# A change to a kernel

A Trainium2 kernel in Tile. Each change is traced through the code before it is run; then its result is given, and at the end why.

## The inputs

From the reference program:

~~~python
D_MODEL = 1024
BATCH = 1
SEQ = 512
DEPTH = 1
HEAD_DIM = 64
A_HEADS = 8
A_KV_HEADS = 2
A_WINDOW = 128
B_HEADS = 8
B_KV_GROUPS = 2
CMP_BLOCK = 32
CMP_STRIDE = 16
CMP_HIDDEN = 256
SLC_BLOCK = 64
SLC_TOPK = 16
NSA_WINDOW = 512
NUM_BUCKETS = 32
MAX_DISTANCE = 128
D_FF = 2816
CONV_WIDTH = 3
Q_BLOCK = 128
EPS = 1e-6
NEG = -1e30
BIG = 1e30
A_Q_DIM = A_HEADS * HEAD_DIM
A_KV_DIM = A_KV_HEADS * HEAD_DIM
B_Q_DIM = B_HEADS * HEAD_DIM
B_KV_DIM = B_KV_GROUPS * HEAD_DIM
B_GATE_DIM = 3 * B_HEADS
IN_SPLITS = (A_Q_DIM, A_KV_DIM, A_KV_DIM, B_Q_DIM, B_KV_DIM, B_KV_DIM, B_KV_DIM, B_KV_DIM, B_KV_DIM, B_KV_DIM, B_GATE_DIM, D_MODEL, D_MODEL)
IN_DIM = sum(IN_SPLITS)
IN_OFFSETS = tuple(int(o) for o in np.cumsum(IN_SPLITS)[:-1])
kernel_name = 'hybrid_swa_nsa_convffn'
_drawn_inputs = setup_inputs
def setup_inputs(seed: int = 0) -> dict:
    key = jax.random.key(seed)
    ks = jax.random.split(key, 20)
    f32 = jnp.float32
    def nrm(k, shape, scale):
        return jax.random.normal(k, shape, f32) * scale
    L, D = DEPTH, D_MODEL
    cmp_in = CMP_BLOCK * HEAD_DIM
    return {
        'x': nrm(ks[0], (BATCH, SEQ, D), 1.0),
        'norm_mix': 1.0 + nrm(ks[1], (L, D), 0.02),
        'w_in': nrm(ks[2], (L, D, IN_DIM), D ** -0.5),
        'attn_sinks': nrm(ks[3], (L, A_HEADS), 0.5),
        'cmp_pos_k': nrm(ks[4], (L, CMP_BLOCK, HEAD_DIM), 0.1),
        'cmp_w1_k': nrm(ks[5], (L, cmp_in, CMP_HIDDEN), cmp_in ** -0.5),
        'cmp_w2_k': nrm(ks[6], (L, CMP_HIDDEN, HEAD_DIM), CMP_HIDDEN ** -0.5),
        'cmp_pos_v': nrm(ks[7], (L, CMP_BLOCK, HEAD_DIM), 0.1),
        'cmp_w1_v': nrm(ks[8], (L, cmp_in, CMP_HIDDEN), cmp_in ** -0.5),
        'cmp_w2_v': nrm(ks[9], (L, CMP_HIDDEN, HEAD_DIM), CMP_HIDDEN ** -0.5),
        'w_up_a': nrm(ks[10], (L, A_Q_DIM, D), A_Q_DIM ** -0.5),
        'w_up_b': nrm(ks[11], (L, B_Q_DIM, D), B_Q_DIM ** -0.5),
        'w_out': nrm(ks[12], (L, D, D), D ** -0.5),
        'norm_ffn': 1.0 + nrm(ks[13], (L, D), 0.02),
        'w_ffn_in': nrm(ks[14], (L, D, 2 * D_FF), D ** -0.5),
        'conv_w': nrm(ks[15], (L, CONV_WIDTH, 2 * D_FF), CONV_WIDTH ** -0.5),
        'conv_b': nrm(ks[16], (L, 2 * D_FF), 0.01),
        'w_ffn_out': nrm(ks[17], (L, D_FF, D), D_FF ** -0.5),
        'rel_bias_table': nrm(ks[18], (NUM_BUCKETS, A_HEADS + B_HEADS), 0.5),
        'norm_final': 1.0 + nrm(ks[19], (D,), 0.02),
    }
def setup_inputs(seed=0):
    import zlib
    import numpy as np
    out = dict(_drawn_inputs(seed))
    spreads = {}
    factors = {'norm_mix': 8.0,
     'attn_sinks': 51.86,
     'cmp_pos_k': 8.0,
     'cmp_pos_v': 10.525,
     'norm_ffn': 3.65,
     'conv_b': 7.658,
     'norm_final': 8.065}
    for name, (base, spread) in spreads.items():
        noise = np.random.default_rng([zlib.crc32(name.encode()), seed]).standard_normal(out[name].shape)
        drawn = base * np.exp(spread * noise) if base else spread * noise
        out[name] = __import__('jax').numpy.asarray(drawn.astype(out[name].dtype))
    for name, factor in factors.items():
        out[name] = (out[name] * factor).astype(out[name].dtype)
    return out
~~~

## The kernel

This version passes the check below. Parts that the changes do not touch are left out, as marked.

~~~python
import numpy as np
import concourse.bass as bass
import concourse.tile as tile
from concourse import mybir
from concourse.masks import make_identity
F32 = mybir.dt.float32
F32R = mybir.dt.float32r
AF = mybir.ActivationFunctionType
ALU = mybir.AluOpType
PSUM = bass.MemoryType.PSUM
P = 128
S = 512
D = 1024
NT = 4
KD = D // P
FF = 2816
NF = FF // P
EPS = 1e-6
HUGE = 3.0e38
COPIES = 32
AORD = 'ka qa0 qa1 kc qa2 h00 qa3 h01 vc h02 ksl h10 qb0 h11 h03 h12 qb1 h13 kw'
GORD = 'ga0 ga1 ga2 ga3 qb2 ga4 qb3 ga5 ga6 ga7 gb6 gb4 gb5 gb7 gb1 gb2 gb3 gb0 u0 u1 u2 u3'
POOLJ = set('ga0 ga1 ga2 ga3 ga4 ga5 ga6 ga7 gb0 gb1 gb2 gb3 gb4 gb6 gb7 h00 h02 h10 h12 h13 ka kc ksl qa2 qa3 qb0 qb1 qb2'.split())
U1J = (0, 1, 2)
WOP = (3, 4, 5, 6, 7)
RATIO = (1.6, 0.34, 1.5, 1.69)
HPJ = 24
BORD = ((3, 2, 1, 0), (1, 3, 2, 0))
FIRST = '''
# ... lines 30 to 35 left out
NPA, NPB = (1, 2, 3), (2, 3)
BANKS = dict(mm=2, sc=2, pt=3, o=1)
SPLIT, CUT = 3, 256
RAW = 3
BLK = {}
for _n, _c in [("kc", 1280), ("vc", 1408), ("ka", 512), ("qa0", 0), ("qa1", 128), ("qa2", 256), ("qa3", 384),
               ("ksl", 1536), ("kw", 1792), ("qb0", 768), ("qb1", 896), ("qb2", 1024), ("qb3", 1152)]:
    BLK[_n] = (len(BLK), _c)
for _i in range(8):
    BLK[f"ga{_i}"] = (len(BLK), 2072 + 128 * _i)
for _i in range(8):
    BLK[f"gb{_i}"] = (len(BLK), 3096 + 128 * _i)
NV = 408
ZW = 640
ZA = 384
def hybrid(tc, x, wv, wblk, w1, w2, wua, wub, wout, wfi, wfo, nmix, nffn, nfin, sinks, par, table, onehot, out):
    nc = tc.nc
    V, A, G = nc.vector, nc.scalar, nc.gpsimd
    T = nc.tensor
    def bc(ap, n):
        return bass.AP(tensor=ap.tensor, offset=ap.offset, ap=[[0, P], [1, n]])
    import contextlib
    es = contextlib.ExitStack()
    with es:
        C = es.enter_context(tc.tile_pool(name="const", bufs=1))
        SM = es.enter_context(tc.tile_pool(name="small", bufs=4))
        SL = es.enter_context(tc.tile_pool(name="slots", bufs=1))
        WR = es.enter_context(tc.tile_pool(name="wring", bufs=3))
        ea = contextlib.ExitStack()
        AT = ea.enter_context(tc.tile_pool(name="attn", bufs=2))
        PS = es.enter_context(tc.tile_pool(name="psum", bufs=2, space=PSUM))
        DR = es.enter_context(tc.tile_pool(name="scratch", bufs=1, space=bass.MemoryType.DRAM))
        def slot(i, shape, dt, name):
            return SL.tile(shape, dt, tag=f"s{i}", name=name)
        def bank(tag, name):
            return PS.tile([P, 512], F32, tag=tag, name=name, bufs=BANKS[tag])
        f = lambda t: t.bitcast(F32)
        def split(hi, lo, src, eng=None):
            A.copy(hi, src)
            step = 256 if eng is G else 1 << 20
            n = hi.shape[-1]
            for c in range(0, n, step):
                sl = (slice(None),) * (len(hi.shape) - 1) + (slice(c, min(c + step, n)),)
                (eng or V).tensor_tensor(lo[sl], src[sl], f(hi)[sl], op=ALU.subtract)
        def weight(src, name, eng=None):
            raw = WR.tile([P, 1024], F32, tag="raw", name=f"raw_{name}", bufs=RAW)
            nc.sync.dma_start(raw, src)
            hl = WR.tile([P, 2, 1024], F32R, tag="hl", name=f"hl_{name}", bufs=3)
            split(hl[:, 0], hl[:, 1], raw, eng)
            return hl
        def three(ps, wh, wl, xh, xl, start, stop):
            T.matmul(ps, wh, xh, start=start, stop=False)
            T.matmul(ps, wh, xl, start=False, stop=False)
            T.matmul(ps, wl, xh, start=False, stop=stop)
        x01 = slot(4, [P, 2, D], F32, "x01")
        x23 = slot(5, [P, 2, D], F32, "x23")
        xt = [(x01, x23)[t // 2][:, t % 2] for t in range(NT)]
        halves = [slice(0, 512), slice(512, 1024)]
        gx = slot(6, [33, D + 256 + 16], F32, "gx")
        grow, tab = gx[:1, :D], gx[:, D + 256 :]
        tabc = gx[:, D : D + 256].rearrange("p (b c h) -> p b c h", b=2, h=8)
        gr = slot(14, [1, 2, D], F32R, "gr")
        og = slot(15, [P, 2, ZA + ZW], F32, "og")
        oh, gsb = og[:33, 0], og[:, 1]
        nsink = SM.tile([P, 8], F32, tag="n8", name="nsink", bufs=1)
        wvr = [slot(7 + h, [P, 4, NV], F32, f"wvr{h}") for h in range(2)]
        wvh = [slot(9 + h, [P, 4, NV], F32R, f"wvh{h}") for h in range(2)]
        wvl = [slot(11 + h, [P, 4, NV], F32R, f"wvl{h}") for h in range(2)]
        warm = C.tile([P, 2], F32, name="warm")
        mhalf = warm[:, 1:2]
        ident = C.tile([P, P], F32, name="ident")
        prm = C.tile([P, par.shape[1]], F32, name="prm")
        cw = lambda tap, blk: prm[:, tap * 44 + blk : tap * 44 + blk + 1]
        cb = lambda blk: prm[:, 132 + blk : 133 + blk]
        pos = [prm[:, 176:192], prm[:, 192:208]]
        valid0 = prm[:, 208:209]
        def rstd_of(ssq, name):
            r = SM.tile([P, 1], F32, tag="rstd", bufs=3, name=f"rstd_{name}")
            V.tensor_scalar(r, ssq, 1.0 / D, EPS, op0=ALU.mult, op1=ALU.add)
            G.tensor_tensor(r, r, mhalf, op=ALU.pow)
            return r
        def transposed(h, dsth, dstl, t, kh, name):
            pt = bank("pt", f"tp_{name}_{t}_{kh}")
            for k in range(4):
                T.transpose(pt[:, k * P : (k + 1) * P], h[:, (4 * kh + k) * P : (4 * kh + k + 1) * P], ident)
            pv = pt.rearrange("p (k q) -> p k q", k=4)
            split(dsth[kh][:, :, t * P : (t + 1) * P], dstl[kh][:, :, t * P : (t + 1) * P], pv)
# ... lines 123 to 126 left out
        VB = slot(13, [P, NT, 4, P], F32R, "VB")
        gate = C.tile([P, NT, 3, 8], F32, name="gate")
        VA = slot(16, [P, NT, 2, P], F32R, "VA")
        one = VA.rearrange("p t n d -> p (t n d)")[:, :512]
        junk = WR.tile([P, D], F32, tag="raw", name="junk", bufs=RAW)
        first = FIRST.split()
        st, ps_v, tp_x, out_v = {}, {}, {}, {}
        pgs = ((0, ZA, 0), (ZA, ZA + 512, 1), (ZA + 512, ZA + ZW, 1))
        def wv_of(w, h, c):
            return w[h][:, 2 * c : 2 * c + 2]
        def busy(n):
            for i in range(n):
                T.matmul(bank("mm", "idle"), one[:, :P], one, start=True, stop=True)
        def out_of(t):
            if t not in out_v:
                ps = ps_v[t][:, 0:384].rearrange("p (n d) -> p n d", d=64)
                out_v[t] = ps[:, 0:2], ps[:, 2:6], SM.tile([P, 24], F32, tag="eg", name=f"eg{t}", bufs=2)
            return out_v[t]
        def do(u):
# ... lines 146 to 156 left out
            elif what in ("sq", "sqa", "sqb"):
                t = n[0]
                if t not in st:
                    st[t] = [SM.tile([P, c], F32, tag=g, bufs=3, name=f"{g}x_{t}") for g, c in (("s2", 2), ("ssq", 1), ("rstd", 1))]
# ... lines 161 to 212 left out
            elif what == "pg":
                V.tensor_copy(tabc, tab.rearrange("p (b h) -> p b h", b=2)[:, :, None].to_broadcast([33, 2, 16, 8]))
                for i, (c0, c1, b) in enumerate(pgs):
                    pgs_t.append(bank("pt", f"pg{c0}"))
                    T.matmul(pgs_t[i][:, : c1 - c0], tabc[:, b].rearrange("p c h -> p (c h)"), oh[:, c0:c1], start=True, stop=True)
            elif what == "pgc":
                for i, (c0, c1, b) in enumerate(pgs):
                    A.copy(gsb[:, c0:c1], pgs_t[i][:, : c1 - c0])
            else:
                raise ValueError(u)
        xlast, pgs_t = [None, None], []
        with tc.manual_schedule():
            V.memset(f(one), 1.0)
            V.memset(warm[:, 0:1], 0.0)
            V.memset(mhalf, -0.5)
            make_identity(nc, ident)
            G.memset(tab, 1.0)
            nc.scalar.dma_start(grow, nmix)
            A.activation(warm[:, 0:1], warm[:, 0:1], AF.Exp)
            for h in range(2):
                nc.sync.dma_start(xt[0][:, halves[h]], x[0:P, halves[h]])
            for h in range(2):
                for c in range(2):
                    nc.sync.dma_start(wv_of(wvr, h, c), wv[h][:, 2 * c : 2 * c + 2])
                if h == 0:
                    nc.sync.dma_start(xt[1], x[P : 2 * P])
            for t in range(2, NT):
                nc.sync.dma_start(xt[t], x[t * P : (t + 1) * P])
            nc.sync.dma_start(tab[:32], table)
            nc.sync.dma_start(oh, onehot)
            nc.sync.dma_start(prm, par)
            nc.sync.dma_start(nsink, bc(sinks, 8))
            gam = [bank("sc", f"gam{h}") for h in range(2)]
            for u in first:
                do(u)
        jobs, done = [], set()
        def proj_job(name, evac, tag="mm"):
            def run(hl):
                ps = bank(tag, f"p_{name}")
                for k in range(KD):
                    sl = slice(k * P, (k + 1) * P)
                    three(ps, hl[:, 0, sl], hl[:, 1, sl], xh(k), xl(k), k == 0, k == KD - 1)
                    yield 0.64
                evac(ps)
            jobs.append((name, lambda: weight(wblk[BLK[name][0]], name, G if name in POOLJ else None), run))
        def hp(on=True):
            return tc.high_priority() if on else contextlib.nullcontext()
        def filler():
            with tc.issue_after(xlast[0].ins), tc.issue_after(xlast[1].ins):
                i, nxt = 0, jobs[0][1]()
            while nxt is not None:
                name, _, run = jobs[i]
                cur, nxt, i = nxt, None, i + 1
                if i < len(jobs):
                    with hp(i >= HPJ), tc.issue_after(xlast[0].ins), tc.issue_after(xlast[1].ins):
                        nxt = jobs[i][1]()
                yield from run(cur)
                done.add(name)
                yield 0.0
        budget = [0.0]
        fl = []
        def fill(us):
            budget[0] += us
            while budget[0] > 0 and fl:
                try:
                    budget[0] -= next(fl[0])
                except StopIteration:
                    fl.clear()
        def need(*names):
            while not done.issuperset(names):
                next(fl[0])
        cx = slot(14, [P, 2016], F32, "cx")
        X = cx[:, :992].rearrange("p (s c) -> p s c", s=16)
        acc1 = [cx[:, 992 + 256 * i : 1248 + 256 * i] for i in range(2)]
        w2r = cx[:, 1504:].rearrange("p (i k c d) -> p i k c d", i=2, k=2, c=2)
        VC = C.tile([32, 2, P], F32R, name="VC")
        VZ = C.tile([P, 4, P], F32R, name="VZ")
        G.memset(f(VZ), 0.0)
        NC = 31
        XX = {}
        def blocks_of(i):
            def evac(ps):
                XX[i] = slot((11, 8)[i], [P, 16, P], F32R, f"XX{i}")
                for c in (62, 126):
                    G.memset(f(XX[i])[:, :, c : c + 2], 0.0)
                for g in range(2):
                    src = ps[64 * g : 64 * g + 64].rearrange("p (c s) -> p s c", s=16)
                    for lp in range(2):
                        for jh in range(2):
                            V.tensor_tensor(
                                X[64 * lp : 64 * lp + 64, 8 * jh : 8 * jh + 8, 31 * g : 31 * g + 31],
                                src[:, lp::2, jh : jh + NC],
                                pos[i][64 * lp : 64 * lp + 64, 8 * jh : 8 * jh + 8, None].to_broadcast([64, 8, NC]),
                                op=ALU.add,
                            )
                split(XX[i][:, :, 0:62], XX[i][:, :, 64:126], X)
            return evac
        def h1_job(i, b):
            def run(hl):
                hl = hl.rearrange("p l (j n) -> p l j n", j=4)
                ph = bank("mm", f"h1_{i}{b}")
                for jj in range(4):
                    for l in range(2):
                        T.matmul(ph[:, :256], XX[i][:, 4 * b + jj], hl[:, l, jj], start=(jj == 0 and l == 0), stop=(jj == 3 and l == 1))
                yield 0.86
                ac = acc1[i]
                if b == 0:
                    A.copy(ac, ph[:, :256])
                else:
                    V.tensor_tensor(ac, ac, ph[:, :256], op=ALU.add)
                if b < 3:
                    return
                hb = AT.tile([62, 256], F32, tag="P", name=f"hb{i}", bufs=8)
                hp = AT.tile([62, 256], F32, tag="P", name=f"hp{i}", bufs=8)
                u = AT.tile([62, 256], F32, tag="P", name=f"u{i}", bufs=8)
                A.copy(hb, ac[64:126])
                V.tensor_tensor(hp, ac[0:62], hb, op=ALU.add)
                A.activation(u, hp, AF.Square)
                V.tensor_scalar(u, u, 0.044715, 1.0, op0=ALU.mult, op1=ALU.add)
                V.tensor_tensor(u, u, hp, op=ALU.mult)
                A.activation(hb, u, AF.Tanh, scale=0.7978845608028654)
                V.scalar_tensor_tensor(hb, hb, 1.0, hp, op0=ALU.add, op1=ALU.mult)
                pt = bank("sc", f"hT{i}")
                for k in range(2):
                    T.transpose(pt[:, 64 * k : 64 * k + 62], hb[:, k * P : (k + 1) * P], ident[:62, :62])
                hT = AT.tile([P, 2, 62], F32, tag="P", name=f"hT_{i}", bufs=8)
                A.mul(hT, pt[:, :128].rearrange("p (k c) -> p k c", k=2)[:, :, :62], 0.5)
                pk = bank("sc", f"cmp_{i}")
                if i == 0:
                    for k in range(2):
                        T.matmul(pk[:, :62], w2r[:, 0, k].rearrange("p c d -> p (c d)"), hT[:, k], start=(k == 0), stop=(k == 1))
                    pv = pk[:, :62].rearrange("p (g c) -> p g c", g=2)
                    ks = KS()
                    G.memset(f(ks)[:, :, :, NC:32], 0.0)
                    split(ks[:, :, 0, :NC], ks[:, :, 1, :NC], pv)
                else:
                    for g in range(2):
                        for k in range(2):
                            T.matmul(pk[:NC, 64 * g : 64 * g + 64], hT[:, k, 31 * g : 31 * g + 31], w2r[:, 1, k, 0], start=(k == 0), stop=(k == 1))
                    pv = pk[:NC, :128].rearrange("p (g d) -> p g d", g=2)
                    split(VC[:NC, :, 0:64], VC[:NC, :, 64:128], pv)
            jobs.append((f"h1_{i}{b}", lambda: weight(w1[i, b], f"w1_{i}_{b}", G if f"h{i}{b}" in POOLJ else None), run))
        def keys(tile_, c0=0):
            def evac(ps):
                for g in range(2):
                    src = ps[64 * g : 64 * g + 64]
                    if c0 is None:
                        src = src.rearrange("p (b k) -> p b k", b=NT)
                        hi, lo = tile_()[:, g, 0, :, 2:], tile_()[:, g, 1, :, 2:]
                    else:
                        hi, lo = tile_()[:, g, 0, c0 : c0 + S], tile_()[:, g, 1, c0 : c0 + S]
                    A.copy(hi[0:64], src)
                    A.copy(hi[64:128], src)
                    V.tensor_tensor(lo[0:64], src, f(hi)[0:64], op=ALU.subtract)
                    V.tensor_tensor(lo[64:128], src, f(hi)[0:64], op=ALU.subtract)
            return evac
        def queries(tile_, r0):
            def evac(ps):
                for c in range(2):
                    a, b = slice(64 * c, 64 * c + 64), slice(64 - 64 * c, 128 - 64 * c)
                    hi = tile_()[a, r0 + c]
                    A.mul(hi, ps[a], -0.125)
                    V.scalar_tensor_tensor(tile_()[b, r0 + c], ps[a], -0.125, f(hi), op0=ALU.mult, op1=ALU.subtract)
            return evac
        made = {}
        def lazy(name, i, shape, dt=F32R):
            def get():
                if name not in made:
                    made[name] = slot(i, shape, dt, name)
                return made[name]
            return get
        def ka():
            if "KA" not in made:
                made["KA"] = slot(6, [P, 2112], F32R, "KA")[:, :2080].rearrange("p (g l b k) -> p g l b k", g=2, l=2, b=NT)
                G.memset(f(made["KA"])[:, :, :, :, 0:2], 0.0)
            return made["KA"]
        KA = ka
        KS = lazy("KS", 7, [P, 2, 2, 32 + S])
        KW = lazy("KW", 8, [P, 2, 2, S])
        QA = [lazy(f"QA{g}", 4 + g, [P, 4, S]) for g in range(2)]
        QB = [lazy(f"QB{g}", (9, 6)[g], [P, 4, S]) for g in range(2)]
        YA = [lazy(f"YA{g}", (12, 15)[g], [P, 2, 2, S]) for g in range(2)]
        YB = [lazy(f"YB{g}", (14, 9)[g], [P, 2, 2, S]) for g in range(2)]
        GA = [lazy(f"GA{h}", 4 + h, [P, 4, S], F32) for h in range(2)]
        GB = [lazy(f"GB{h}", (11, 16)[h], [P, 4, S], F32) for h in range(2)]
        def gates(Gt, m):
            return lambda ps: A.copy(Gt[m // 4]()[:, m % 4], ps)
        evacs = dict(kc=blocks_of(0), vc=blocks_of(1), ka=keys(KA, None), ksl=keys(KS, 32), kw=keys(KW),
                     qa0=queries(QA[0], 0), qa1=queries(QA[0], 2), qa2=queries(QA[1], 0), qa3=queries(QA[1], 2),
                     qb0=queries(QB[0], 0), qb1=queries(QB[0], 2))
        for nm in AORD.split():
            if nm[0] == "h":
                h1_job(int(nm[1]), int(nm[2]))
            else:
                proj_job(nm, evacs[nm])
        sig, last_exp, last_y = [None], [None], [None]
        def gates_a():
            if not sig[0]:
                need(*(f"ga{m}" for m in range(8)))
                with tc.issue_after(last_exp[0].ins):
                    for h in range(2):
                        sig[0] = A.activation(GA[h](), GA[h](), AF.Sigmoid)
        def exp(*a, **k):
            with tc.issue_after(sig[0].ins) if sig[0] else contextlib.nullcontext():
                last_exp[0] = A.activation(a[0], a[1], AF.Exp, **k)
        def up_job(mp):
            def run(hl):
                gates_a()
                for mm in range(2):
                    m = 2 * mp + mm
                    ps = bank("mm", f"up0_{m}")
                    for k in range(4):
                        sl = slice((mm * 4 + k) * P, (mm * 4 + k + 1) * P)
                        y = YA[k // 2]()[:, k % 2]
                        three(ps, hl[:, 0, sl], hl[:, 1, sl], y[:, 0], y[:, 1], k == 0, k == 3)
                        yield 0.64
                    gt = GA[m // 4]()[:, m % 4]
                    V.tensor_tensor(gt, gt, ps, op=ALU.mult)
            jobs.append((f"u{mp}", lambda: weight(wua[mp], f"up0_{mp}", G), run))
        for nm in GORD.split():
            if nm[0] == "u":
                up_job(int(nm[1]))
            elif nm[0] == "q":
                proj_job(nm, queries(QB[1], 2 * (int(nm[2]) - 2)))
            else:
                proj_job(nm, gates(GA if nm[1] == "a" else GB, int(nm[2])))
        fl.append(filler())
        need(AORD.split()[0])
        for i in range(2):
            for c in range(2):
                nc.sync.dma_start(w2r[:, i, :, c], w2[i].rearrange("(k p) d -> p k d", p=P))
        gdr = DR.tile([COPIES, 8, ZA + ZW], F32, name="gdr")
        rows = gdr.rearrange("(u c) h z -> u (c h) z", u=2)
        for u in range(2):
            nc.sync.dma_start(rows[u], gsb)
        gd = gdr[:, :, :]
        def toeplitz(dst, h0, nh, col, n):
            w = ZA + ZW
            for p0 in range(0, P, COPIES):
                nc.sync.dma_start(
                    dst[p0 : p0 + COPIES],
                    bass.AP(tensor=gd.tensor, offset=gd.offset + h0 * w + col + 127 - p0,
                            ap=[[8 * w - 1, COPIES], [w, nh], [1, n]]),
                )
        TA = slot(10, [P, 2112], F32, "TA")[:, :2064].rearrange("p (h y) -> p h y", h=8)
        V.tensor_scalar(TA[:, :, P], nsink, -1.0, None, op0=ALU.mult)
        V.memset(TA[:, :, P + 1], 1e30)
        toeplitz(TA[:, :, :P], 0, 8, 0, P)
        toeplitz(TA[:, :, P + 2 :], 0, 8, P, P)
        def scores(ptile, Q, r, b, Kt, g, c0, n, Tt, h, y0, nm, cmp=None):
            ps = bank("sc", "scores")
            q = Q[:, r, b * P : (b + 1) * P]
            lo = 32 if cmp else 0
            T.matmul(ps[:, : lo + n], q, Kt[:, g, 0, c0 - lo : c0 + n], start=True, stop=False)
            T.matmul(ps[:, : lo + n], q, Kt[:, g, 1, c0 - lo : c0 + n], start=False, stop=True)
            if cmp:
                cmp(ps)
                ps = ps[:, lo:]
            V.tensor_tensor_reduce(ptile[:, :n], ps[:, :n], Tt[:, h, y0 : y0 + n], 1.0, HUGE, ALU.add, ALU.min, nm)
            return 2 * max(0.107, n * 0.00042)
        def probs_T(srcs, n, kslice):
            pt = bank("pt", "pT")
            for r in range(4):
                T.transpose(pt[:n, r * P : (r + 1) * P], srcs[r][:, kslice], ident)
            ph = AT.tile([P, 512], F32R, tag="pth", name="pth")
            pl = AT.tile([P, 512], F32R, tag="ptl", name="ptl")
            split(ph[:n], pl[:n], pt[:n])
            return ph, pl
        def o_out(po, dst, b):
            tmp = AT.tile([64, 512], F32, tag="otmp", name="otmp", bufs=1)
            A.copy(tmp, po[64:128])
            y = AT.tile([P, 2, P], F32, tag="oy", name="oy")
            t4 = tmp.rearrange("p (a c q) -> p a c q", a=2, c=2)
            p4 = po[0:64].rearrange("p (a c q) -> p a c q", a=2, c=2)
            for c in range(2):
                V.tensor_tensor(y[64 * c : 64 * c + 64], p4[:, :, c], t4[:, :, c], op=ALU.add)
            sl = slice(b * P, (b + 1) * P)
            last_y[0] = A.copy(dst[:, :, 0, sl], y)
            V.tensor_tensor(dst[:, :, 1, sl], y, f(dst[:, :, 0, sl]), op=ALU.subtract)
        def unit_a(b, g):
# ... lines 493 to 495 left out
            def s1():
                nm = SM.tile([P, 4], F32, tag="nma", name="nma", bufs=2)
                sm = SM.tile([P, 4], F32, tag="sma", name="sma", bufs=2)
                pr = []
                for r in range(4):
                    p = AT.tile([P, 512], F32, tag="P", name="Pa", bufs=8)
# ... lines 502 to 531 left out
        def unit_b(b, g, br, st):
# ... lines 533 to 535 left out
            def s1():
                Q, Tt = QB[g](), TB[g]
                nm = SM.tile([P, 4], F32, tag="nmb", name="nmb", bufs=2)
                sm = SM.tile([P, 4], F32, tag="smb", name="smb", bufs=2)
# ... lines 540 to 542 left out
                if br == 1:
                    nc_, sc_ = (SM.tile([P, 4], F32, tag=t_, name=t_, bufs=2) for t_ in ("nmc", "smc"))
                    pcs = mine["pcs"] = AT.tile([P, 4, 32], F32, tag="pcs", name="pcs")
                    pv = pcs[:, :, :ncmp]
                    G.memset(pcs[:, :, ncmp:], 0.0)
                def cmp_max(r, src):
                    V.tensor_tensor_reduce(pcs[:, r, :ncmp], src, Tt[:, r, ys], 1.0, HUGE, ALU.add, ALU.min, nc_[:, r : r + 1])
                def cmp_soft():
                    V.tensor_tensor(pv, pv, nc_[:, :, None].to_broadcast([P, 4, ncmp]), op=ALU.subtract)
                    exp(pv, pv, scale=-1.0)
                    V.tensor_reduce(sc_, pv, axis=mybir.AxisListType.X, op=ALU.add)
                    V.reciprocal(sc_, sc_)
                    V.tensor_tensor(sc_, sc_, gate[:, b, 0, 4 * g : 4 * g + 4], op=ALU.mult)
                    V.tensor_tensor(pv, pv, sc_[:, :, None].to_broadcast([P, 4, ncmp]), op=ALU.mult)
# ... lines 557 to 567 left out
                for r in range(4):
                    p = AT.tile([P, 512], F32, tag="P", name="Pb", bufs=8)
# ... lines 570 to 580 left out
            def cmp_T():
                pt = bank("pt", "pcT")
                T.transpose(pt[:, :P], mine["pcs"].rearrange("p r c -> p (r c)"), ident)
                ph = AT.tile([P, 512], F32R, tag="pth", name="pch")
                pl = AT.tile([P, 512], F32R, tag="ptl", name="pcl")
                split(ph[:, :P], pl[:, :P], pt[:, :P])
                return ph[:, :P], pl[:, :P]
            def s2():
# ... lines 589 to 603 left out
                for i in range(len(todo) + 1):
# ... lines 605 to 613 left out
                    prev = cur
                    yield 0.86
                if br == 2:
                    o_out(po, YB[g](), b)
                yield 0.0
            return s1, s2
        pend = [None]
        def step(gen, ratio):
            if gen is None:
                return False
            try:
                fill(next(gen) * RATIO[ratio])
                return True
            except StopIteration:
                return False
        def run_unit(unit, ratio):
            g1 = unit[0]() if unit else None
            g2 = pend[0][1]() if pend[0] else None
            while True:
                a = step(g1, ratio)
                b = step(g2, ratio)
                if not (a or b):
                    break
            pend[0] = unit
        need("ka", "qa0", "qa1")
        for b in range(NT):
            run_unit(unit_a(b, 0), 0)
        need("qa2", "qa3")
        for b in range(NT):
            run_unit(unit_a(b, 1), 1)
        TB = []
        for g in range(2):
            TB.append(slot((11, 10)[g], [P, 4, 512], F32, f"TB{g}"))
            toeplitz(TB[g], 4 * g, 4, ZA, 512)
            if g:
                gates_a()
            need(*(("ksl", "qb0", "qb1", "kw", "h1_03", "h1_13"), ("qb2", "qb3"))[g])
            for r in range(4):
                A.copy(VZ[32 * r : 32 * r + NC, r], f(VC)[:NC, g])
            for b in BORD[g]:
# ... lines 654 to 656 left out
        run_unit(None, 3)
        if fl:
            need(*GORD.split())
        GA, GB = [t() for t in GA], [t() for t in GB]
        YA, YB = [t() for t in YA], [t() for t in YB]
        ea.close()
        AT = es.enter_context(tc.tile_pool(name="ffn", bufs=2))
        tags = [t_ for i in range(4) for t_ in ("mm", "pt", "sc", "o") if BANKS[t_] > i]
        cyc = [0]
        def dense(name):
            cyc[0] += 1
            return bank(tags[cyc[0] % 8], name)
        with tc.issue_after(last_y[0].ins):
            for m in range(8):
                A.activation(GB[m // 4][:, m % 4], GB[m // 4][:, m % 4], AF.Sigmoid)
        MH = [slot(7 + h, [P, 4, S], F32R, f"MH{h}") for h in range(2)]
        ML = [slot((13, 6)[h], [P, 4, S], F32R, f"ML{h}") for h in range(2)]
        for mp in range(4):
            hl = weight(wub[mp], f"up1_{mp}", G if mp in U1J else None)
            for mm in range(2):
                m = 2 * mp + mm
                ps = dense(f"up1_{m}")
                for k in range(4):
                    sl = slice((mm * 4 + k) * P, (mm * 4 + k + 1) * P)
                    y = YB[k // 2][:, k % 2]
                    three(ps, hl[:, 0, sl], hl[:, 1, sl], y[:, 0], y[:, 1], k == 0, k == 3)
                gt = GB[m // 4][:, m % 4]
                V.tensor_tensor(gt, gt, ps, op=ALU.mult)
                V.tensor_tensor(gt, gt, GA[m // 4][:, m % 4], op=ALU.add)
                split(MH[m // 4][:, m % 4], ML[m // 4][:, m % 4], gt)
        NS = slot(12, [P, D], F32, "nffn")
        nc.sync.dma_start(NS, bc(nffn, D))
        X1 = [slot((14, 15)[h], [P, 2, D], F32, f"X1_{h}") for h in range(2)]
        x1 = [X1[t // 2][:, t % 2] for t in range(NT)]
        for t in range(NT):
            nc.sync.dma_start(x1[t], x[t * P : (t + 1) * P])
        hls = []
        for k in range(KD):
            weng = G if k in WOP else None
            if k < 3:
                hl = weight(wout[k], f"wout{k}", weng)
            else:
                raw = WR.tile([P, 1024], F32, tag="raw", name=f"raw_wo{k}", bufs=RAW)
                nc.sync.dma_start(raw, wout[k])
                hl = slot((10, 0, 1, 2, 3)[k - 3], [P, 2, 1024], F32R, f"hl_wo{k}")
                split(hl[:, 0], hl[:, 1], raw, weng)
            hls.append(hl)
        hTh = [slot(4 + h, [P, 4, S], F32R, f"hTh{h}") for h in range(2)]
        hTl = [slot((9, 16)[h], [P, 4, S], F32R, f"hTl{h}") for h in range(2)]
        for t in range(NT):
            acc = [bank(("mm", "sc", "o", "mm", "sc")[(2 * t + h) % 5], f"wo{t}{h}") for h in range(2)]
            for h in range(2):
                for k in range(KD):
# ... lines 710 to 712 left out
            s2 = SM.tile([P, 2], F32, tag="s2", bufs=3, name=f"s2_{t}")
            for h in range(2):
                sl = slice(h * 512, (h + 1) * 512)
                V.tensor_tensor(x1[t][:, sl], x1[t][:, sl], acc[h], op=ALU.add)
                junk = AT.tile([P, D], F32, tag="junk", name=f"junk2{t}{h}", bufs=1)
                A.activation(junk[:, :512], x1[t][:, sl], AF.Square, accum_out=s2[:, h : h + 1])
            ssq = SM.tile([P, 1], F32, tag="ssq", bufs=3, name=f"ssq2_{t}")
            V.tensor_tensor(ssq, s2[:, 0:1], s2[:, 1:2], op=ALU.add)
            r = rstd_of(ssq, f"n2_{t}")
            hn = AT.tile([P, D], F32, tag="hn", name=f"hn{t}", bufs=1)
# ... lines 723 to 726 left out
        AH = [slot(slots_h[i], [P, 4, S], F32R, f"AH{i}") for i in range(6)]
        AL = [slot(slots_l[i], [P, 4, S], F32R, f"AL{i}") for i in range(4)]
        AL += [AT.tile([P, (4, 2)[i], S], F32R, name=f"ALx{i}", bufs=1) for i in range(2)]
        for i in range(NF):
            cv = []
            for half in range(2):
# ... lines 733 to 735 left out
                for c0, c1 in ((0, CUT), (CUT, 512)) if 2 * i + half < SPLIT else ((0, 512),):
                    for k in range(KD):
                        sl = slice(k * P, (k + 1) * P)
                        three(ps[:, c0:c1], hl[:, 0, sl], hl[:, 1, sl], hTh[k // 4][:, k % 4, c0:c1], hTl[k // 4][:, k % 4, c0:c1],
                              k == 0, k == KD - 1)
                c = AT.tile([P, S], F32, tag=f"cv{half}", name=f"cv{blk}")
                A.activation(c, ps, AF.Identity, scale=cw(2, blk), bias=cb(blk))
                V.scalar_tensor_tensor(c[:, 1:], ps[:, : S - 1], cw(1, blk), c[:, 1:], op0=ALU.mult, op1=ALU.add)
                V.scalar_tensor_tensor(c[:, 2:], ps[:, : S - 2], cw(0, blk), c[:, 2:], op0=ALU.mult, op1=ALU.add)
                cv.append(c)
            A.activation(cv[1], cv[1], AF.Silu)
            V.tensor_tensor(cv[0], cv[0], cv[1], op=ALU.mult)
            split(AH[i // 4][:, i % 4], AL[i // 4][:, i % 4], cv[0])
        NFN = slot(4, [P, D], F32, "nfin")
        nc.sync.dma_start(NFN, bc(nfin, D))
        s3 = SM.tile([P, 8], F32, tag="n8", name="s3", bufs=1)
        s2s = [s3[:, 2 * t : 2 * t + 2] for t in range(NT)]
        def fo_mm(po, t, hl, kk, k):
            ah = AH[k // 4][:, k % 4, t * P : (t + 1) * P]
            al = AL[k // 4][:, k % 4, t * P : (t + 1) * P]
            wh, wl = hl[:, 0, kk * 512 : (kk + 1) * 512], hl[:, 1, kk * 512 : (kk + 1) * 512]
            T.matmul(po[t], ah, wh, start=(k == 0), stop=False)
            T.matmul(po[t], ah, wl, start=False, stop=False)
            T.matmul(po[t], al, wh, start=False, stop=(k == NF - 1))
        for h in range(2):
            po = [dense(f"fo{h}{t}") for t in range(NT)]
# ... lines 762 to 770 left out
            for t in range(NT):
# ... lines 772 to 774 left out
                junk = AT.tile([P, D], F32, tag="junk", name=f"junk3{t}{h}", bufs=1)
# ... lines 776 to 784 left out
                for c in range(2):
                    sl = slice(512 + 256 * c, 768 + 256 * c)
                    V.tensor_tensor(xo[:, sl], xo[:, sl], po[t][:, 256 * c : 256 * c + 256], op=ALU.add)
                    sc = SM.tile([P, 1], F32, tag="ssq", bufs=3, name=f"ssq3_{t}{c}")
                    A.activation(junk[:, sl], xo[:, sl], AF.Square, accum_out=sc)
                    V.scalar_tensor_tensor(ms, sc, 1.0 / D, ms, op0=ALU.mult, op1=ALU.add)
                r = SM.tile([P, 1], F32, tag="rstd", bufs=3, name=f"rstd_n3_{t}")
                G.tensor_tensor(r, ms, mhalf, op=ALU.pow)
                V.scalar_tensor_tensor(xo[:, 512:], xo[:, 512:], r, NFN[:, 512:], op0=ALU.mult, op1=ALU.mult)
                A.mul(xo[:, :512], xo[:, :512], r)
                for c in (1, 0):
                    nc.sync.dma_start(out[t * P : (t + 1) * P, halves[c]], xo[:, halves[c]])
def _bucket(d):
    import math
    d = np.maximum(d, 0)
    big = 16 + (np.log(np.maximum(d, 1).astype(np.float32) / np.float32(16)) / math.log(8.0) * 16).astype(np.int32)
    return np.where(d < 16, d, np.minimum(big, 31))
def _onehot():
    oh = np.zeros((33, ZA + ZW), np.float32)
    for c0, dist, hi in ((0, 255 - np.arange(ZA), 128), (ZA, 511 - np.arange(ZW), 1 << 30)):
        b = _bucket(dist)
        oh[b, c0 + np.arange(len(dist))] = -1.0
        oh[32, c0 : c0 + len(dist)] = np.where((dist < 0) | (dist >= hi), 1e30, 0.0)
    return oh
# ... lines 809 to 821 left out
    par = np.concatenate([cols44(n(conv_w)[0]), cols44(n(conv_b)[0]), posr(cmp_pos_k), posr(cmp_pos_v),
                          (np.arange(P) >= 31).astype(np.float32)[:, None]], axis=1)
# ... lines 824 to 827 left out
        wv=c(wvc.reshape(2, 4, P, NV).transpose(0, 2, 1, 3)),
        wblk=kblk(cols, KD),
        w1=c(w1s).reshape(2, 4, P, 1024),
        w2=c(np.stack([n(cmp_w2_k)[0], n(cmp_w2_v)[0]])),
        wua=up(n(w_up_a)[0]), wub=up(n(w_up_b)[0]),
        wout=c(n(w_out)[0]).reshape(KD, P, D),
        wfi=c(np.stack([fib[:NF], fib[NF:]], axis=1)).reshape(2 * NF, P, 1024),
        wfo=c(fo).reshape(2, NF // 2, P, 1024),
        nmix=c(n(norm_mix)), nffn=c(n(norm_ffn)), nfin=c(n(norm_final))[None],
        sinks=c(n(attn_sinks)), par=c(par), table=c(n(rel_bias_table)), onehot=_onehot(),
    )
def kernel(**inputs):
# ... lines 840 to 844 left out
    for name, a in _layout(**inputs).items():
        arrays[f"in_{name}_dram"] = a
        args[name] = nc.dram_tensor(f"in_{name}_dram", a.shape, mybir.dt.from_np(a.dtype), kind="ExternalInput").ap()
    out = nc.dram_tensor("out_0_dram", (S, D), F32, kind="ExternalOutput").ap()
# ... lines 849 to 853 left out
~~~

## The check

Each version is built for the chip and then run in the instruction-level simulator with its race detector on. The run must end, and the outputs must be finite and agree with the reference within bounds. A version can fail by a data race, a semaphore race, a deadlock, NaN or inf, wrong values, a read of memory that it has not written, or a refusal by the build. The simulator fills memory that was never written with NaN and refuses most reads of bytes that still belong to an earlier tile. Tile gives a tile its slot at its first write; tiles of one tag take their slots in the order in which the code first writes them, while other ready work may be reordered; a deadlock over slots is found when the kernel is built. The race detector takes semaphore waits and drains, with what follows from them, as order. Queue order serves between TensorE's matmuls and transposes, except in the row-tile case below; on another engine it does not order a compute instruction's write after an earlier compute instruction's read, whatever the distance. It also counts as data races, when nothing orders them, two engines on one PSUM bank and 32-partition quadrant, reads included; two matmuls from different row tiles of one tiling mode into one bank and quadrant; and two Pool instructions in which different Q7 cores both read or both write the same 16 partitions, the cores being counted from each operand's start partition. A wait on an engine's compute instruction covers its earlier compute instructions. Most reads of SBUF or PSUM bytes last written under another tensor's name are refused, padding included.

## Change 1, to the kernel above

~~~diff
--- before.py
+++ after.py
@@ -48,22 +48,75 @@
 NV = 408
 ZW = 640
 ZA = 384
+def order_of(n):
+    return range(n)
+class Later:
+    def __init__(self, make):
+        self.make, self.made = make, None
+    def now(self):
+        if self.made is None:
+            self.made = self.make()
+        return self.made
+    def __getitem__(self, at):
+        return Later(lambda: self.now()[at])
+    def rearrange(self, *a, **k):
+        return Later(lambda: self.now().rearrange(*a, **k))
+    def bitcast(self, dt):
+        return Later(lambda: self.now().bitcast(dt))
+    def to_broadcast(self, shape):
+        return Later(lambda: self.now().to_broadcast(shape))
+def now(a):
+    return a.now() if isinstance(a, Later) else a
+class Steps:
+    def __init__(self):
+        self.steps, self.writing, self.cuts, self.result = [], True, True, {}
+    def cut(self):
+        self.cuts = True
+    def engine(self, real):
+        return Engine(self, real)
+    def pool(self, real):
+        return Pool(self, real)
+    def add(self, real, name, a, k):
+        if self.cuts or real is not self.merging or self.steps[-1][0] is not real:
+            self.steps.append((real, []))
+            self.cuts = False
+        self.steps[-1][1].append((name, a, k))
+        return len(self.steps) - 1
+    def issue(self, i):
+        real, calls = self.steps[i]
+        for name, a, k in calls:
+            self.result[i] = getattr(real, name)(*(now(v) for v in a), **{n: now(v) for n, v in k.items()})
+class Engine:
+    def __init__(self, rec, real):
+        self.rec, self.real = rec, real
+    def __getattr__(self, name):
+        if not self.rec.writing:
+            return getattr(self.real, name)
+        return lambda *a, **k: self.rec.add(self.real, name, a, k)
+class Pool:
+    def __init__(self, rec, real):
+        self.rec, self.real = rec, real
+    def tile(self, *a, **k):
+        if not self.rec.writing:
+            return self.real.tile(*a, **k)
+        return Later(lambda: self.real.tile(*a, **k))
 def hybrid(tc, x, wv, wblk, w1, w2, wua, wub, wout, wfi, wfo, nmix, nffn, nfin, sinks, par, table, onehot, out):
     nc = tc.nc
-    V, A, G = nc.vector, nc.scalar, nc.gpsimd
-    T = nc.tensor
+    rec = Steps()
+    rec.merging = nc.tensor
+    V, A, G, T, Q = (rec.engine(e) for e in (nc.vector, nc.scalar, nc.gpsimd, nc.tensor, nc.sync))
     def bc(ap, n):
         return bass.AP(tensor=ap.tensor, offset=ap.offset, ap=[[0, P], [1, n]])
     import contextlib
     es = contextlib.ExitStack()
     with es:
         C = es.enter_context(tc.tile_pool(name="const", bufs=1))
-        SM = es.enter_context(tc.tile_pool(name="small", bufs=4))
-        SL = es.enter_context(tc.tile_pool(name="slots", bufs=1))
-        WR = es.enter_context(tc.tile_pool(name="wring", bufs=3))
+        SM = rec.pool(es.enter_context(tc.tile_pool(name="small", bufs=4)))
+        SL = rec.pool(es.enter_context(tc.tile_pool(name="slots", bufs=1)))
+        WR = rec.pool(es.enter_context(tc.tile_pool(name="wring", bufs=3)))
         ea = contextlib.ExitStack()
-        AT = ea.enter_context(tc.tile_pool(name="attn", bufs=2))
-        PS = es.enter_context(tc.tile_pool(name="psum", bufs=2, space=PSUM))
+        AT = rec.pool(ea.enter_context(tc.tile_pool(name="attn", bufs=2)))
+        PS = rec.pool(es.enter_context(tc.tile_pool(name="psum", bufs=2, space=PSUM)))
         DR = es.enter_context(tc.tile_pool(name="scratch", bufs=1, space=bass.MemoryType.DRAM))
         def slot(i, shape, dt, name):
             return SL.tile(shape, dt, tag=f"s{i}", name=name)
@@ -72,14 +125,15 @@
         f = lambda t: t.bitcast(F32)
         def split(hi, lo, src, eng=None):
             A.copy(hi, src)
-            step = 256 if eng is G else 1 << 20
-            n = hi.shape[-1]
-            for c in range(0, n, step):
-                sl = (slice(None),) * (len(hi.shape) - 1) + (slice(c, min(c + step, n)),)
-                (eng or V).tensor_tensor(lo[sl], src[sl], f(hi)[sl], op=ALU.subtract)
+            if eng is None:
+                V.tensor_tensor(lo, src, f(hi), op=ALU.subtract)
+                return
+            for c in range(0, 1024, 256):
+                sl = slice(c, c + 256)
+                eng.tensor_tensor(lo[:, sl], src[:, sl], f(hi)[:, sl], op=ALU.subtract)
         def weight(src, name, eng=None):
             raw = WR.tile([P, 1024], F32, tag="raw", name=f"raw_{name}", bufs=RAW)
-            nc.sync.dma_start(raw, src)
+            Q.dma_start(raw, src)
             hl = WR.tile([P, 2, 1024], F32R, tag="hl", name=f"hl_{name}", bufs=3)
             split(hl[:, 0], hl[:, 1], raw, eng)
             return hl
@@ -104,6 +158,7 @@
         warm = C.tile([P, 2], F32, name="warm")
         mhalf = warm[:, 1:2]
         ident = C.tile([P, P], F32, name="ident")
+        make_identity(nc, ident)
         prm = C.tile([P, par.shape[1]], F32, name="prm")
         cw = lambda tap, blk: prm[:, tap * 44 + blk : tap * 44 + blk + 1]
         cb = lambda blk: prm[:, 132 + blk : 133 + blk]
@@ -221,30 +276,29 @@
             else:
                 raise ValueError(u)
         xlast, pgs_t = [None, None], []
-        with tc.manual_schedule():
-            V.memset(f(one), 1.0)
-            V.memset(warm[:, 0:1], 0.0)
-            V.memset(mhalf, -0.5)
-            make_identity(nc, ident)
-            G.memset(tab, 1.0)
-            nc.scalar.dma_start(grow, nmix)
-            A.activation(warm[:, 0:1], warm[:, 0:1], AF.Exp)
-            for h in range(2):
-                nc.sync.dma_start(xt[0][:, halves[h]], x[0:P, halves[h]])
-            for h in range(2):
-                for c in range(2):
-                    nc.sync.dma_start(wv_of(wvr, h, c), wv[h][:, 2 * c : 2 * c + 2])
-                if h == 0:
-                    nc.sync.dma_start(xt[1], x[P : 2 * P])
-            for t in range(2, NT):
-                nc.sync.dma_start(xt[t], x[t * P : (t + 1) * P])
-            nc.sync.dma_start(tab[:32], table)
-            nc.sync.dma_start(oh, onehot)
-            nc.sync.dma_start(prm, par)
-            nc.sync.dma_start(nsink, bc(sinks, 8))
-            gam = [bank("sc", f"gam{h}") for h in range(2)]
-            for u in first:
-                do(u)
+        V.memset(f(one), 1.0)
+        V.memset(warm[:, 0:1], 0.0)
+        V.memset(mhalf, -0.5)
+        G.memset(tab, 1.0)
+        A.dma_start(grow, nmix)
+        A.activation(warm[:, 0:1], warm[:, 0:1], AF.Exp)
+        for h in range(2):
+            Q.dma_start(xt[0][:, halves[h]], x[0:P, halves[h]])
+        for h in range(2):
+            for c in range(2):
+                Q.dma_start(wv_of(wvr, h, c), wv[h][:, 2 * c : 2 * c + 2])
+            if h == 0:
+                Q.dma_start(xt[1], x[P : 2 * P])
+        for t in range(2, NT):
+            Q.dma_start(xt[t], x[t * P : (t + 1) * P])
+        Q.dma_start(tab[:32], table)
+        Q.dma_start(oh, onehot)
+        Q.dma_start(prm, par)
+        Q.dma_start(nsink, bc(sinks, 8))
+        gam = [bank("sc", f"gam{h}") for h in range(2)]
+        for u in first:
+            do(u)
+            rec.cut()
         jobs, done = [], set()
         def proj_job(name, evac, tag="mm"):
             def run(hl):
@@ -255,17 +309,13 @@
                     yield 0.64
                 evac(ps)
             jobs.append((name, lambda: weight(wblk[BLK[name][0]], name, G if name in POOLJ else None), run))
-        def hp(on=True):
-            return tc.high_priority() if on else contextlib.nullcontext()
         def filler():
-            with tc.issue_after(xlast[0].ins), tc.issue_after(xlast[1].ins):
-                i, nxt = 0, jobs[0][1]()
+            i, nxt = 0, jobs[0][1]()
             while nxt is not None:
                 name, _, run = jobs[i]
                 cur, nxt, i = nxt, None, i + 1
                 if i < len(jobs):
-                    with hp(i >= HPJ), tc.issue_after(xlast[0].ins), tc.issue_after(xlast[1].ins):
-                        nxt = jobs[i][1]()
+                    nxt = jobs[i][1]()
                 yield from run(cur)
                 done.add(name)
                 yield 0.0
@@ -275,12 +325,15 @@
             budget[0] += us
             while budget[0] > 0 and fl:
                 try:
+                    rec.cut()
                     budget[0] -= next(fl[0])
+                    rec.cut()
                 except StopIteration:
                     fl.clear()
         def need(*names):
             while not done.issuperset(names):
                 next(fl[0])
+                rec.cut()
         cx = slot(14, [P, 2016], F32, "cx")
         X = cx[:, :992].rearrange("p (s c) -> p s c", s=16)
         acc1 = [cx[:, 992 + 256 * i : 1248 + 256 * i] for i in range(2)]
@@ -314,7 +367,9 @@
                 for jj in range(4):
                     for l in range(2):
                         T.matmul(ph[:, :256], XX[i][:, 4 * b + jj], hl[:, l, jj], start=(jj == 0 and l == 0), stop=(jj == 3 and l == 1))
-                yield 0.86
+                    if jj == 1:
+                        yield 0.43
+                yield 0.43
                 ac = acc1[i]
                 if b == 0:
                     A.copy(ac, ph[:, :256])
@@ -405,16 +460,14 @@
                 h1_job(int(nm[1]), int(nm[2]))
             else:
                 proj_job(nm, evacs[nm])
-        sig, last_exp, last_y = [None], [None], [None]
+        sig, last_y = [None], [None]
         def gates_a():
             if not sig[0]:
                 need(*(f"ga{m}" for m in range(8)))
-                with tc.issue_after(last_exp[0].ins):
-                    for h in range(2):
-                        sig[0] = A.activation(GA[h](), GA[h](), AF.Sigmoid)
+                for h in range(2):
+                    sig[0] = A.activation(GA[h](), GA[h](), AF.Sigmoid)
         def exp(*a, **k):
-            with tc.issue_after(sig[0].ins) if sig[0] else contextlib.nullcontext():
-                last_exp[0] = A.activation(a[0], a[1], AF.Exp, **k)
+            A.activation(a[0], a[1], AF.Exp, **k)
         def up_job(mp):
             def run(hl):
                 gates_a()
@@ -440,16 +493,16 @@
         need(AORD.split()[0])
         for i in range(2):
             for c in range(2):
-                nc.sync.dma_start(w2r[:, i, :, c], w2[i].rearrange("(k p) d -> p k d", p=P))
+                Q.dma_start(w2r[:, i, :, c], w2[i].rearrange("(k p) d -> p k d", p=P))
         gdr = DR.tile([COPIES, 8, ZA + ZW], F32, name="gdr")
         rows = gdr.rearrange("(u c) h z -> u (c h) z", u=2)
         for u in range(2):
-            nc.sync.dma_start(rows[u], gsb)
+            Q.dma_start(rows[u], gsb)
         gd = gdr[:, :, :]
         def toeplitz(dst, h0, nh, col, n):
             w = ZA + ZW
             for p0 in range(0, P, COPIES):
-                nc.sync.dma_start(
+                Q.dma_start(
                     dst[p0 : p0 + COPIES],
                     bass.AP(tensor=gd.tensor, offset=gd.offset + h0 * w + col + 127 - p0,
                             ap=[[8 * w - 1, COPIES], [w, nh], [1, n]]),
@@ -622,7 +675,9 @@
             if gen is None:
                 return False
             try:
-                fill(next(gen) * RATIO[ratio])
+                us = next(gen)
+                rec.cut()
+                fill(us * RATIO[ratio])
                 return True
             except StopIteration:
                 return False
@@ -644,10 +699,10 @@
         TB = []
         for g in range(2):
             TB.append(slot((11, 10)[g], [P, 4, 512], F32, f"TB{g}"))
+            need(*(("ksl", "qb0", "qb1", "kw", "h1_03", "h1_13"), ("qb2", "qb3"))[g])
             toeplitz(TB[g], 4 * g, 4, ZA, 512)
             if g:
                 gates_a()
-            need(*(("ksl", "qb0", "qb1", "kw", "h1_03", "h1_13"), ("qb2", "qb3"))[g])
             for r in range(4):
                 A.copy(VZ[32 * r : 32 * r + NC, r], f(VC)[:NC, g])
             for b in BORD[g]:
@@ -657,8 +712,12 @@
         run_unit(None, 3)
         if fl:
             need(*GORD.split())
-        GA, GB = [t() for t in GA], [t() for t in GB]
-        YA, YB = [t() for t in YA], [t() for t in YB]
+        with tc.manual_schedule():
+            for i in order_of(len(rec.steps)):
+                rec.issue(i)
+        rec.writing = False
+        GA, GB = [now(t()) for t in GA], [now(t()) for t in GB]
+        YA, YB = [now(t()) for t in YA], [now(t()) for t in YB]
         ea.close()
         AT = es.enter_context(tc.tile_pool(name="ffn", bufs=2))
         tags = [t_ for i in range(4) for t_ in ("mm", "pt", "sc", "o") if BANKS[t_] > i]
@@ -666,7 +725,7 @@
         def dense(name):
             cyc[0] += 1
             return bank(tags[cyc[0] % 8], name)
-        with tc.issue_after(last_y[0].ins):
+        with tc.issue_after(rec.result[last_y[0]].ins):
             for m in range(8):
                 A.activation(GB[m // 4][:, m % 4], GB[m // 4][:, m % 4], AF.Sigmoid)
         MH = [slot(7 + h, [P, 4, S], F32R, f"MH{h}") for h in range(2)]
@@ -685,11 +744,11 @@
                 V.tensor_tensor(gt, gt, GA[m // 4][:, m % 4], op=ALU.add)
                 split(MH[m // 4][:, m % 4], ML[m // 4][:, m % 4], gt)
         NS = slot(12, [P, D], F32, "nffn")
-        nc.sync.dma_start(NS, bc(nffn, D))
+        Q.dma_start(NS, bc(nffn, D))
         X1 = [slot((14, 15)[h], [P, 2, D], F32, f"X1_{h}") for h in range(2)]
         x1 = [X1[t // 2][:, t % 2] for t in range(NT)]
         for t in range(NT):
-            nc.sync.dma_start(x1[t], x[t * P : (t + 1) * P])
+            Q.dma_start(x1[t], x[t * P : (t + 1) * P])
         hls = []
         for k in range(KD):
             weng = G if k in WOP else None
@@ -697,7 +756,7 @@
                 hl = weight(wout[k], f"wout{k}", weng)
             else:
                 raw = WR.tile([P, 1024], F32, tag="raw", name=f"raw_wo{k}", bufs=RAW)
-                nc.sync.dma_start(raw, wout[k])
+                Q.dma_start(raw, wout[k])
                 hl = slot((10, 0, 1, 2, 3)[k - 3], [P, 2, 1024], F32R, f"hl_wo{k}")
                 split(hl[:, 0], hl[:, 1], raw, weng)
             hls.append(hl)
@@ -747,7 +806,7 @@
             V.tensor_tensor(cv[0], cv[0], cv[1], op=ALU.mult)
             split(AH[i // 4][:, i % 4], AL[i // 4][:, i % 4], cv[0])
         NFN = slot(4, [P, D], F32, "nfin")
-        nc.sync.dma_start(NFN, bc(nfin, D))
+        Q.dma_start(NFN, bc(nfin, D))
         s3 = SM.tile([P, 8], F32, tag="n8", name="s3", bufs=1)
         s2s = [s3[:, 2 * t : 2 * t + 2] for t in range(NT)]
         def fo_mm(po, t, hl, kk, k):
@@ -793,7 +852,7 @@
                 V.scalar_tensor_tensor(xo[:, 512:], xo[:, 512:], r, NFN[:, 512:], op0=ALU.mult, op1=ALU.mult)
                 A.mul(xo[:, :512], xo[:, :512], r)
                 for c in (1, 0):
-                    nc.sync.dma_start(out[t * P : (t + 1) * P, halves[c]], xo[:, halves[c]])
+                    Q.dma_start(out[t * P : (t + 1) * P, halves[c]], xo[:, halves[c]])
 def _bucket(d):
     import math
     d = np.maximum(d, 0)
~~~

### Trace

1. Hunks in diff order.
 - New classes `Later`, `Steps`, `Engine` and `Pool` delay tile creation and engine calls.
 - `V, A, G, T, Q` become recorders. Pools SM, SL, WR, AT and PS are wrapped; C and DR stay real.
 - `split` and `weight`: the `hi.shape` loop becomes one V subtract, or four 256-column slices on `eng`.
 - `make_identity` moves up beside `ident`.
 - The prologue leaves `tc.manual_schedule()`; cuts are added.
 - `filler` loses `issue_after` and `hp`; `fill`, `need` and `step` gain cuts.
 - `h1_job` yields 0.43 twice, the first time inside the matmul group.
 - `gates_a` and `exp` lose their ordering edges.
 - DMAs go through `Q`; in the TB loop, `need` moves before `toeplitz`.
 - After `need(*GORD...)`, everything recorded is issued under `manual_schedule`, then `writing = False`.
 - `last_y` becomes a step index. The remaining hunks are `nc.sync` to `Q`.

2. Does `Later` support every operation used while recording? The printed uses are indexing, `rearrange`, `bitcast` and `to_broadcast`, as in `tab.rearrange(...)[:, :, None].to_broadcast(...)`. All four are defined. The only `.shape` reads on such tiles were in `split`, and they are gone. `now(v)` resolves each positional and keyword argument, so `accum_out=` and an AP `bias` resolve too. `gd.tensor` comes from real DR. The hidden parts of `do`, `unit_a` and `unit_b` cannot be checked here.

3. Is a tile made more than once? `now` stores `self.made`. Each slice is a new `Later`, but it calls the same parent, so `x01[:, 0]` and `x01[:, 1]` share one tile. The lambdas bind `self`, `at`, `a` and `k` as call locals, so no loop variable is shared.

4. Does merging change the order? `add` appends only when the last step is also `nc.tensor` and no cut is pending; otherwise it opens a new step. `order_of(n)` is `range(n)`, so issue order equals recorded order. A matmul never passes another engine's call.

5. Return values. `last_y[0] = A.copy(...)` gives an index. Scalar steps never merge, so `rec.result[last_y[0]]` is that copy's own instruction, and `.ins` applies. `sig[0]` is an index far above 0, so `not sig[0]` still works. The `.ins` uses on `xlast` and `last_exp` are removed.

6. `split` shapes. With `eng=G`, the callers are `weight` and the `wout` loop, both with `hl[:, 0]` of [P, 1024]. The slices 0:256, 256:512, 512:768 and 768:1024 cover it. Without `eng`, the old step of 1<<20 made one trip, so the single subtract is the same instruction.

7. The main question: the attention part now has fixed program order on each engine. Does any tile's first write come before, in that order, the last reader of the tile whose slot it needs? Such a case would be a slot deadlock if that reader, or work that it needs, is queued behind the blocked write. Steps 8 to 11 follow the tags.

8. SL slots, bufs=1.
 - s11: wvl0, XX0, TB0, GB0. XX0 is last read in h03. `toeplitz(TB[0])` now follows `need(... "h1_03" ...)`, so the move closes what the old order would have blocked on the sync queue.
 - s10: wvh1, TA, TB1. TA is read in unit_a's first stages, before the TB loop.
 - s8: wvr1, XX1, KW. AORD puts h13 before kw.
 - s6: gx, KA, QB1. qb2 is in GORD, after every unit_a s1.
 - s4 and s5: QA, then GA; GA jobs begin after kw, by which time unit_a s1 is finished.
 - s9: QB0 then YB1, and s14: cx then YB0. Both writers are unit_b outputs of the right group.
 - s16: VA then GB1. gb6 follows ga7.

9. GB0 over TB0: could gb1 be recorded while group 0 still reads TB0? Filler cost up to gb1's evacuation: ga0..ga3, qb2, ga4, qb3, ga5..ga7, gb6, gb4, gb5, gb7, gb1 are 15 jobs of 5.12, or 76.8. The group 0 budget, estimated from printed yields: scores for 512, 384, 256 and 128 keys (the last charged at the floor of 0.107) give about 4.7 per branch, 9.5 for two; second stages at 0.86 give about 27. Times 1.5 or 1.69 this is about 56 to 63. That is short of 76.8, though it is an estimate because some yields and the unit call are left out.

10. Tag "P", bufs=8, shared by probability tiles (four per unit, two units live) and hb, hp, u, hT. If h03 ended inside a unit pair, 8 live tiles plus hb would block: the scalar copy of hb would wait on transposes recorded later. Filler cost from kc on: kc 5.1, qa2 10.2, h00 11.1, qa3 16.2, h01 17.1, vc 22.2, h02 23.1, ksl 28.2, h10 29.0, qb0 34.2, h11 35.0, h03 35.9. Group 0 of unit_a spends about 16.5 at ratio 1.6, and group 1 about 4.4 at 0.34, so the filler stands near vc at about 21.

11. Rings and banks. `hl` has 3 buffers with cur and nxt live; `raw` has 3. "pth"/"ptl" have 2: prev and cur, prev consumed before the next. "sc" banks, after the prologue, die within one `scores` call, in `unit_b`'s first stage (the `cmp` bank) or in `h1_job`'s sequence. "mm" is held by one filler job at a time after the prologue. "o" has one second stage at a time. "otmp" with bufs=1 dies within `o_out`. None needs a later reader.

12. The mid-group yield in `h1_job`: `ph[:, :256]` accumulates 4 x 2 matmuls with start only at the first. Work placed between goes to other banks ("sc", "pt", "o"), as no other "mm" user runs. The Trainium skill's PSUM page ties the clearing by a first matmul to its own bank and quadrants, so the partial sum survives.

13. The end of recording. `now(t())` makes GA, GB, YA and YB real before the FFN part, and `writing = False` turns the wrappers into direct calls. `ea.close()` comes after all steps are issued, so no attention tile is made in a closed pool. MH and the rest are new real tiles. The inner `Q` in `scores` and `unit_b` is a local and does not reach `toeplitz`.

14. Removed orderings. `issue_after` on exp, sigmoid and xlast carried no data; data dependencies are still tracked. `ident` is written by `make_identity` before any recorded transpose is issued. VZ is copied from VC rows :31 after `need` of h1_13, which writes those rows. Sync DMAs still wait through tile dependencies.

15. Weighing. No printed fault was found. The riskiest new point is fixed program order over slots: "P" at h03 and s11 at GB0. The first is closed by h03 falling in `need`; the second rests on the estimated margin of 14 to 20. If it fails, a slot deadlock at build is the likeliest form, then an unsupported `Later` use in hidden lines. The forecast is a pass.

Verdict before the run: it passes the check (chance of passing: 77 in 100).

### Result

The version passed the check.

## Why change 1 passed

A near version deadlocked:

~~~text
DeadlockException: Deadlock detected!
Tile nffn_3727 (needed by I-3728, InstDMACopy from kernel.py::747) is waiting for a slot of tag 's12' of pool 'slots' (bufs=1); all of that tag's slots are held by YA0_668.
Tile TB0_1161 (needed by I-1162, InstDMACopy from kernel.py::88) is waiting for a slot of tag 's11' of pool 'slots' (bufs=1); all of that tag's slots are held by XX0_638.
Tile X1_1_3730 (needed by I-3733, InstDMACopy from kernel.py::751) is waiting for a slot of tag 's15' of pool 'slots' (bufs=1); all of that tag's slots are held by YA1_1013.
If the tiles on a line above must be live at the same time, raise bufs= for their tag or give some of them another tag.
[cut]
~~~

From that version to this one:

~~~diff
--- before.py
+++ after.py
@@ -700,8 +700,8 @@
         for g in range(2):
             TB.append(slot((11, 10)[g], [P, 4, 512], F32, f"TB{g}"))
+            need(*(("ksl", "qb0", "qb1", "kw", "h1_03", "h1_13"), ("qb2", "qb3"))[g])
             toeplitz(TB[g], 4 * g, 4, ZA, 512)
             if g:
                 gates_a()
-            need(*(("ksl", "qb0", "qb1", "kw", "h1_03", "h1_13"), ("qb2", "qb3"))[g])
             for r in range(4):
                 A.copy(VZ[32 * r : 32 * r + NC, r], f(VC)[:NC, g])
~~~

Recorded calls are issued by `for i in order_of(len(rec.steps))` under `tc.manual_schedule()`, so each queue keeps its written order. The easiest break is slot s11. XX0 takes it through `(11, 8)[i]`, TB0 through `(11, 10)[g]`, with `bufs=1`. XX0 is read as `XX[i][:, 4 * b + jj]` until job h1_03.

In the near version `toeplitz(TB[g], ...)` stood before `need(...)`. At that point h1_03 had not been recorded, so TB0's first DMA on the sync queue waited for XX0. The sync DMAs that load the remaining weights came behind it, and h1_03 needs its weight: a circle. The message names the wait: TB0 for s11, held by XX0. That the weight loads close the circle is likely, since the message does not name them. The nffn and X1_1 lines, which wait on YA0 and YA1, are likely downstream.

Now `need(... "h1_03" ...)` comes first, so every reader of XX0 precedes TB0's DMA. The kernel before the change had the old order too; there this part was outside `manual_schedule`, and ready weight loads could be reordered ahead.

The deciding rule is in the task's terms and the code: a tile takes its slot at first write, and fixed queue order cannot step past a blocked DMA. Such a deadlock gives no program.

On a chip. No chip run of this version is shown, and a pass in the simulator leaves that open.

The trace in hindsight. The forecast was right. Step 8 decided it: "the move closes what the old order would have blocked on the sync queue", which the near run confirms.

Step 9 miscounts: "about 56 to 63". Its own 9.5 + 27 = 36.5 gives about 55 to 62 at 1.5 and 1.69, so the margin under 76.8 is about 15 to 22, and step 15's "14 to 20" follows the slip.

Steps 9 and 10 rest on guessed yields in the left-out parts of `unit_a` and `unit_b`; step 8's s4, s5, s6 and s16 entries lean on the same pacing. Step 2 left the hidden uses of `Later` open. The pass settles all of these for the simulator: no slot deadlock and no unsupported call. The exact budgets run in every build but are not shown.

To carry over. When a change fixes issue order, check for each reused single-buffer slot that everything the old tile's last reader needs, its weight loads included, is written on that queue before the new tile's first DMA.
